# A change to a kernel

A Trainium2 kernel in Tile for eight cores. Each change is traced through the code before it is run; then its result is given, and at the end why.

## The inputs

From the reference program:

~~~python
D_MODEL = 1024
BATCH = 1
SEQ = 1024
DEPTH = 1
HEAD_DIM = 64
BLOCK_Q = 128
N_SB_HEADS = 4
DIL_PATTERNS = ((128, 1), (512, 4), (2048, 16))
N_DIL_GROUPS = len(DIL_PATTERNS)
N_DIL_HEADS = 4
N_FOX_HEADS = 4
N_DIFF_HEADS = 4
DIFF_QK_DIM = HEAD_DIM // 2
N_BRANCH = 4
BRANCH_WIDTH = 4 * HEAD_DIM
D_FF = 4 * D_MODEL
RMS_EPS = 1e-6
N_ALIBI = N_DIL_GROUPS * N_DIL_HEADS + N_DIFF_HEADS
SB_W = N_SB_HEADS * HEAD_DIM
DIL_W = N_DIL_GROUPS * N_DIL_HEADS * HEAD_DIM
FOX_W = N_FOX_HEADS * HEAD_DIM
DIFF_QK_W = N_DIFF_HEADS * 2 * DIFF_QK_DIM
DIFF_V_W = N_DIFF_HEADS * HEAD_DIM
GATE_W = N_BRANCH * D_MODEL
SPLIT_SIZES = (SB_W,) * 3 + (DIL_W,) * 3 + (FOX_W,) * 3 + (N_FOX_HEADS,) + (DIFF_QK_W, DIFF_QK_W, DIFF_V_W) + (GATE_W,)
D_IN = sum(SPLIT_SIZES)
SPLIT_OFFSETS = tuple(sum(SPLIT_SIZES[:i + 1]) for i in range(len(SPLIT_SIZES) - 1))
kernel_name = 'hybrid_gated_four_mixer_decoder'
_drawn_inputs = setup_float32
def setup_float32(seed: int = 0) -> dict:
    key = jax.random.key(0)
    ks = jax.random.split(key, 16)
    nrm = lambda k, shape, scale: jax.random.normal(k, shape, jnp.float32) * scale
    return {
        'x': nrm(ks[0], (BATCH, SEQ, D_MODEL), 1.0),
        'mix_norm_g': 1.0 + nrm(ks[1], (DEPTH, D_MODEL), 0.05),
        'w_in': nrm(ks[2], (DEPTH, D_MODEL, D_IN), D_MODEL ** -0.5),
        'b_forget': jax.random.uniform(ks[3], (DEPTH, N_FOX_HEADS), jnp.float32, 1.0, 4.0),
        'lambda_q1': nrm(ks[4], (DEPTH, DIFF_QK_DIM), 0.1),
        'lambda_k1': nrm(ks[5], (DEPTH, DIFF_QK_DIM), 0.1),
        'lambda_q2': nrm(ks[6], (DEPTH, DIFF_QK_DIM), 0.1),
        'lambda_k2': nrm(ks[7], (DEPTH, DIFF_QK_DIM), 0.1),
        'diff_norm_g': 1.0 + nrm(ks[8], (DEPTH, HEAD_DIM), 0.05),
        'w_branch': nrm(ks[9], (DEPTH, N_BRANCH, BRANCH_WIDTH, D_MODEL), BRANCH_WIDTH ** -0.5),
        'w_out': nrm(ks[10], (DEPTH, D_MODEL, D_MODEL), D_MODEL ** -0.5),
        'mlp_norm_g': 1.0 + nrm(ks[11], (DEPTH, D_MODEL), 0.05),
        'w_up': nrm(ks[12], (DEPTH, D_MODEL, D_FF), D_MODEL ** -0.5),
        'w_down': nrm(ks[13], (DEPTH, D_FF, D_MODEL), D_FF ** -0.5),
        'final_norm_g': 1.0 + nrm(ks[14], (D_MODEL,), 0.05),
    }
def setup_float32(seed=0):
    import zlib
    import numpy as np
    out = dict(_drawn_inputs(seed))
    spreads = {}
    factors = {'lambda_k1': 3.351, 'lambda_q2': 6.506, 'lambda_k2': 6.227, 'diff_norm_g': 2.957}
    for name, (base, spread) in spreads.items():
        noise = np.random.default_rng([zlib.crc32(name.encode()), seed]).standard_normal(out[name].shape)
        drawn = base * np.exp(spread * noise) if base else spread * noise
        out[name] = __import__('jax').numpy.asarray(drawn.astype(out[name].dtype))
    for name, factor in factors.items():
        out[name] = (out[name] * factor).astype(out[name].dtype)
    return out
def setup_inputs():
    return {k: jnp.asarray(v).astype(jnp.bfloat16) for k, v in setup_float32(0).items()}
~~~

## The kernel

This version passes the check below. Parts that the changes do not touch are left out, as marked.

~~~python
import numpy as np
import ml_dtypes
from concourse import mybir, bass
from concourse.replica_groups import get_dma_mask_from_physical, logical_to_physical_core_id
from concourse.libnrt import PhysicalAddress
AF = mybir.ActivationFunctionType
AL = mybir.AluOpType
AX = mybir.AxisListType
BF = mybir.dt.bfloat16
# ... lines 10 to 17 stand in the diff
def _masks():
    out = np.zeros((2, 128, len(MASKS), 128), np.float32)
    a = np.arange(128)
    row, col = a[:, None], a[None, :]
    for r in range(2):
        def put(n, v):
            out[r, :, MI[n], :] = v
        def neg(ok):
            return np.where(ok, 0.0, NEG)
        d0s, d0t = [], []
        for o in range(2):
            kr = r if o == 0 else 1 - r
            dS = 2 * (row - col) + r - kr
            dT = -2 * (row - col) + r - kr
            put(f"SC{o}", neg(dS >= 0))
            put(f"TC{o}", neg(dT >= 0))
            put(f"ST{o}", (dT > 0).astype(np.float32))
            put(f"SN{o}", neg(dT > 0))
            kk = np.arange(-64, 128)[None, :]
            dd = 2 * (row - kk) + r - kr
            d0s.append(neg((dd >= 0) & (dd <= 128)))
            qq = np.arange(0, 192)[None, :]
            dd = 2 * (qq - row) + r - kr
            d0t.append(neg((dd >= 0) & (dd <= 128)))
        out[r, :, MI["D0S"]:MI["D0S"] + 3, :] = np.concatenate(d0s, 1).reshape(128, 3, 128)
        out[r, :, MI["D0T"]:MI["D0T"] + 3, :] = np.concatenate(d0t, 1).reshape(128, 3, 128)
        put("D1Sd", neg(row >= col))
        put("D1Sp", neg(col >= row))
        put("D1Td", neg(col >= row))
        put("D1Tp", neg(row >= col))
        put("D2S", neg((row // 64 == col // 64) & (row >= col)))
        put("D2T", neg((row // 64 == col // 64) & (col >= row)))
        put("UGE", -(row >= col).astype(np.float32))
        put("UXO", -(2 * row + 1 - r >= 2 * col + r).astype(np.float32))
        put("UOX", -(2 * row + r >= 2 * col + 1 - r).astype(np.float32))
        put("MONE", -np.ones((128, 128)))
    return _bf(out.reshape(2, 128, -1))
def _pieces(v):
    v = np.asarray(v, np.float64)
    hi = v.astype(ml_dtypes.bfloat16).astype(np.float64)
    mid = (v - hi).astype(ml_dtypes.bfloat16).astype(np.float64)
    lo = (v - hi - mid).astype(ml_dtypes.bfloat16).astype(np.float64)
    return [hi, mid, lo]
def _augs():
    q = np.zeros((8, 7, 6, 512))
    k = np.zeros((8, 7, 8, 512))
    i = np.arange(512)
    cls1 = np.concatenate([c + 2 * np.arange(256) for c in range(2)])
    cls2 = np.concatenate([c + 8 * np.arange(64) for c in range(8)])
# ... lines 67 to 91 left out
def kernel(tc, ins, outs):
    nc = tc.nc
    pe, act, dve, pool, sp = nc.tensor, nc.scalar, nc.vector, nc.gpsimd, nc.sync
    ET = mybir.EngineType
    GROUP = [list(range(8))]
    c_mask = nc.inline_tensor(_masks(), name="c_mask")
    c_id = nc.inline_tensor(_bf(np.eye(128)), name="c_id")
# ... lines 99 to 102 left out
    c_ab = nc.inline_tensor(np.array([[[-1.0, 0.0]], [[0.0, -1.0]]], np.float32), name="c_ab")
    w_in = ins["w_in"][0].rearrange("(k p) c -> p k c", p=128)
    DS = 32 ** -0.5
    with tc.sbuf_pool(name="cst", bufs=1) as cp, tc.sbuf_pool(name="main", bufs=1) as mp, \
            tc.psum_pool(name="ps", bufs=1) as pp:
        def bank(shape, dt=F32, name="T", tag="T"):
            return pp.tile(shape, dt, name=name, tag=tag, bufs={"T": 3, "O": 1, "gp": 2, "S": 2}[tag])
        def mt(shape, dt, name, off, bufs=1, tag=None):
            return mp.tile(shape, dt, name=name, tag=tag or name, bufs=bufs, offset=int(off * KB))
        xt = mt([128, 4, 1024], BF, "xt", 0)
        idt = cp.tile([128, 128], BF, name="idt")
        ident = idt[:]
# ... lines 115 to 121 stand in the diff
        act.dma_start(out=idt[:], in_=c_id[:, :])
        xv = ins["x"][0].rearrange("(j i r) d -> r j i d", r=2, i=128)
        for j in range(4):
            sp.dma_start(out=xt[:, j, :], in_=xv[bass.ds(pr, 1), j].rearrange("o i d -> (o i) d"))
        def wcol(dst, base):
            sp.dma_start(out=dst, in_=w_in[:, :, bass.ds(ph * 64 + base, 64)])
        for s, base in enumerate((512, 2304, 3584, 4356)):
            wcol(WV[:, :, s * 64:(s + 1) * 64], base)
        sp.dma_start(out=WV[:, :, 256:257], in_=w_in[:, :, bass.ds(ph + 3840, 1)])
        bases = (0, 3072, 256, 3328, 768, 3844, 1536, 4100, 1024, 1280, 1792, 2048, 2560, 2816)
        for s in (2, 3, 6, 7, 0, 1, 4, 5, 8, 9, 10, 11, 12, 13):
            wcol(W[:, :, s, :], bases[s])
        bfg = cp.tile([128, 1], BF, name="bfg")
        sp.dma_start(out=bfg[:], in_=ins["b_forget"][0:1, bass.ds(ph, 1)].broadcast_to([128, 1]))
        fc = cp.tile([128, 132], F32, name="fc")
        sp.dma_start(out=fc[:], in_=c_f[:, :])
# ... lines 138 to 146 stand in the diff
        sp.dma_start(out=KA[64:71].rearrange("p s c -> p (s c)"),
                     in_=c_ak[bass.ds(pid, 1)].rearrange("o p f -> (o p) f"))
        mk = cp.tile([128, len(MASKS), 128], BF, name="mk")
        def M(n, w=1):
            return mk[:, MI[n]:MI[n] + w, :].rearrange("p m c -> p (m c)")
        lamv = cp.tile([128, 4, 32], BF, name="lamv")
        for n, nm_ in enumerate(("lambda_q1", "lambda_k1", "lambda_q2", "lambda_k2")):
            sp.dma_start(out=lamv[:, n, :], in_=ins[nm_][0:1, :].broadcast_to([128, 32]))
        dg = cp.tile([128, 64], BF, name="dg")
        sp.dma_start(out=dg[:], in_=ins["diff_norm_g"][0:1, :].broadcast_to([128, 64]))
        g2T = cp.tile([128, 8], BF, name="g2T")
        sp.dma_start(out=g2T[:], in_=ins["mlp_norm_g"][0].rearrange("(k p) -> p k", p=128))
        xl = cp.tile([128, 1024], BF, name="xl")
        xlv = ins["x"][0].rearrange("(c i r) d -> c r i d", r=2, i=64)
        for p in range(2):
            sp.dma_start(out=xl[p * 64:(p + 1) * 64, :],
                         in_=xlv[bass.ds(pid, 1), p].rearrange("o i d -> (o i) d"))
        ar = act.partition_id()
# ... lines 165 to 168 left out
        def spin(n):
            for m in range(n):
                pe.matmul(bank([128, 512], name="spin", tag=("O", "gp")[m % 2])[:], lhsT=zero[:, 0:128], rhs=zero[:], start=True, stop=True)
# ... lines 172 to 182 left out
        hT = mt([128, 8, 512], BF, "hT", 34.25)
# ... lines 184 to 194 left out
        def scale(t):
# ... lines 196 to 236 left out
        def zstep(S):
            j0 = S % 4
# ... lines 239 to 246 left out
        act.activation(KA[0:64, 0, :], ps[64:128, :], AF.Copy)
        ps = proj(3, "S")
        dve.tensor_copy(KA[0:64, 2, :], ps[0:64, :])
        dve.tensor_copy(KA[0:64, 1, :], ps[64:128, :])
        moves = [(KA[0:64, 3:6, :], KA[0:64, 0:3, :]), (SBK[:, 1, :], SBK[:, 0, :]),
                 (Vt[:, 4:8], Vt[:, 0:4]), (fl[:, 4:8], fl[:, 0:4])]
        with tc.collective(replica_groups=GROUP, shared_outs=[m[0] for m in moves], sems=1, stream="pair") as cc:
            for arm in tc.SwitchCoreId([ET.Pool], n=512):
                peer = logical_to_physical_core_id(arm.logical ^ 1, arm.node_id_4)
                pa = PhysicalAddress.from_phys(peer, node_id=arm.node_id_4)
                mask = get_dma_mask_from_physical(int(arm) % 128, peer)
                for dst, src in moves:
                    cc.remote_dma(dst, src, remote_sem=cc.sems[0], pid=pa.pnc, routing_id=pa.rid, dma_engine_mask=mask)
            cc.wait_inc(cc.sems[0], 16 * len(moves), acquire=[m[0] for m in moves])
        ps = proj(0)
        act.activation(SBQ[:], ps[0:64, :], AF.Copy, scale=0.125)
# ... lines 263 to 269 stand in the diff
        dve.tensor_scalar(QA[32:64, 2, :], ps[96:128, :], DS, None, AL.mult)
        zstep(0)
        zstep(1)
        ps = proj(4)
        dve.tensor_scalar(QA[0:64, 4, :].rearrange("p (c m) -> p c m", c=2), perm(ps[0:64, :], 2), 0.125, None, AL.mult)
        dve.tensor_scalar(QA[0:64, 5, :].rearrange("p (c m) -> p c m", c=8), perm(ps[64:128, :], 8), 0.125, None, AL.mult)
# ... lines 276 to 278 left out
        pool.tensor_scalar(nbf[:], bfg[:], -1.0, None, AL.mult)
        fsp = cp.tile([128, 8], F32, name="fsp")
        act.activation(fsp[:], fl[:], AF.Softplus, scale=-1.0, bias=nbf[:])
        ps = proj(5)
        dve.tensor_copy(KA[0:64, 6, :].rearrange("p (c m) -> p c m", c=2), perm(ps[0:64, :], 2))
        dve.tensor_copy(KA[0:64, 7, :].rearrange("p (c m) -> p c m", c=8), perm(ps[64:128, :], 8))
# ... lines 285 to 318 left out
        wbr = mt([128, 2, 4, 1024], BF, "wbr", 142.75)
# ... lines 320 to 324 left out
        sp.dma_start(out=wo[:], in_=ins["w_out"][0].rearrange("(k p) d -> p k d", p=128))
        g3 = cp.tile([128, 1024], BF, name="g3")
        sp.dma_start(out=g3[:], in_=ins["final_norm_g"].rearrange("(o d) -> o d", o=1).broadcast_to([128, 1024]))
        wupv = ins["w_up"][0].rearrange("(k p) (f c) -> f p k c", p=128, c=512)
        wdnv = ins["w_down"][0].rearrange("(f q p) d -> f p q d", p=128, q=4)
        wup, wdn = [None] * 8, [None] * 8
        for f, off in ((5, 158.75), (6, 166.75), (0, 0), (1, 8), (2, 16), (3, 24), (4, 58.25)):
# ... lines 332 to 335 left out
        for j in range(1, 4):
            w = 512 - 128 * j
            pool.tensor_tensor(sp2[:, off2[j]:off2[j] + w], spt[:, j, 0:w], spt[:, 4 + j, 0:w], AL.add)
        lp = cp.tile([128, 2, 32], F32, name="lp")
        pool.tensor_tensor(lp[:], lamv[:, 0:4:2, :], lamv[:, 1:4:2, :], AL.mult)
        ls = cp.tile([128, 2], F32, name="ls")
        dve.tensor_reduce(ls[:], lp[:], AX.X, AL.add)
        le = cp.tile([128, 2], F32, name="le")
        act.activation(le[:], ls[:], AF.Exp)
        nlam = cp.tile([128, 1], F32, name="nlam")
        pool.tensor_tensor(nlam[:], le[:, 1:2], le[:, 0:1], AL.subtract)
        pool.tensor_scalar(nlam[:], nlam[:], -0.2, None, AL.add)
        dg8 = cp.tile([128, 64], F32, name="dg8")
        pool.tensor_scalar(dg8[:], dg[:], 0.8, None, AL.mult)
        nm = cp.tile([128, 6, 4], BF, name="nm")
        nmp = cp.tile([128, 3, 2, 2], BF, name="nmp")
# ... lines 352 to 358 stand in the diff
                pe.matmul(mr[0:1, j * 128:(j + 1) * 128], lhsT=nm[:, slot, j:j + 1], rhs=ident, start=True, stop=True)
            return mr
# ... lines 361 to 384 stand in the diff
        def smax_dil():
            for j in range(4):
                S = bank([128, 512], name="S", tag="S")
                f0 = 0 if j else 64
                view = S[:, 0:384].rearrange("p (o c) -> p o c", o=2)[:, :, f0:192]
                keys = KA[0:71, 2:6:3, :][:, :, max(0, 128 * j - 64):128 * j + 128]
# ... lines 391 to 410 stand in the diff
            act.activation(mrow[:], m0[0:1, :], AF.Copy)
            m1 = maxrow(4)
            dve.tensor_tensor(mrow[:].rearrange("o (m c) -> o m c", c=2), mrow[:].rearrange("o (m c) -> o m c", c=2),
                              m1[0:1, :].rearrange("o (c m) -> o m c", c=2), AL.min)
            m2 = maxrow(5)
            dve.tensor_tensor(mrow[:].rearrange("o (m c) -> o m c", c=8), mrow[:].rearrange("o (m c) -> o m c", c=8),
                              m2[0:1, :].rearrange("o (c m) -> o m c", c=8), AL.min)
            dve.tensor_copy(QA[64:65, 3, :], mrow[:])
            act.activation(QA[64:65, 4, :].rearrange("o (c m) -> o c m", c=2), perm(mrow[:], 2), AF.Copy)
            dve.tensor_copy(QA[64:65, 5, :].rearrange("o (c m) -> o c m", c=8), perm(mrow[:], 8))
        def newP():
            return mt([128, 512], BF, "PT", 97.75, bufs=5)
        def pv_dense(O, P, S, mix, n):
            j0 = S % 4
# ... lines 425 to 459 stand in the diff
                    pe.matmul(T[:, 0:w], lhsT=M(tri), rhs=spt[:, 4 * o2 + j0, 0:w], start=False, stop=j0 == 3 and o2 == 1)
                for j2 in range(j0 + 1, 4):
# ... lines 462 to 479 stand in the diff
            def score1(b):
                w = 256 if b % 2 == 0 else 128
# ... lines 482 to 497 stand in the diff
                if s < 8:
                    j0 = s % 4
                    w = 192 if j0 < 3 else 128
                    pe.matmul(D[0:65, j0 * 128:j0 * 128 + w], lhsT=Vt[:, s, 1, 0:65], rhs=P[:, 0:w],
                              start=s == 0, stop=False, skip_group_check=True)
                    return
                b = s - 8
                c, mb = b // 2, b % 2
                w = 256 if mb == 0 else 128
                od1 = D[0:65, :].rearrange("v (m c) -> v c m", c=2)
                od2 = D[0:65, :].rearrange("v (m c) -> v c m", c=8)
                pe.matmul(od1[:, c, mb * 128:mb * 128 + w], lhsT=V12[:, 0, b, 0:65], rhs=P[:, 0:w],
# ... lines 510 to 518 stand in the diff
                    if k == 7:
                        act.activation(G[:, :, d, :], gp[:].rearrange("p (s i) -> p s i", s=8), AF.Tanh, scale=0.5)
                    if k % 2 == 1:
# ... lines 522 to 576 stand in the diff
            pool.tensor_tensor(dss[:], dss[:], mhalf[:, 0:4], AL.pow)
            yield
# ... lines 579 to 671 stand in the diff
        st = cp.tile([128, 8], F32, name="st")
        scr = mt([128, 1024], BF, "scr", 100.75)
        def resid(half):
            c = slice(half * 512, half * 512 + 512)
# ... lines 676 to 700 stand in the diff
            act.activation(scr[:, c], x1[:, c], AF.Square, accum_out=st[:, half:half + 1])
        dve.tensor_tensor(st[:, 2:3], st[:, 0:1], st[:, 1:2], AL.add)
        dve.tensor_scalar(st[:, 2:3], st[:, 2:3], 1.0 / 1024, 1e-6, AL.mult, AL.add)
# ... lines 704 to 718 stand in the diff
        for n, c in enumerate((slice(0, 512), slice(512, 768), slice(768, 1024))):
            for f in range(8):
                for q in range(4):
                    pe.matmul(dn[n][:], lhsT=aT[:, f, q, :], rhs=wdn[f][:, q, c],
                              start=f == 0 and q == 0, stop=f == 7 and q == 3)
            dve.scalar_tensor_tensor(x1[:, c], dn[n][:], st[:, 3:4], x1[:, c], AL.mult, AL.add)
            act.activation(scr[:, c], x1[:, c], AF.Square, accum_out=st[:, 4 + n:5 + n])
            dve.tensor_tensor(x1[:, c], x1[:, c], g3[:, c], AL.mult)
        dve.tensor_reduce(st[:, 7:8], st[:, 4:7], AX.X, AL.add)
        dve.tensor_scalar(st[:, 7:8], st[:, 7:8], 1.0 / 1024, 1e-6, AL.mult, AL.add)
        pool.tensor_tensor(st[:, 7:8], st[:, 7:8], mhalf[:, 0:1], AL.pow)
        parts = [slice(c * 256, c * 256 + 256) for c in range(4)]
        for n, c in enumerate(parts):
            if n % 2 == 0:
                dve.tensor_scalar(of[:, c], x1[:, c], st[:, 7:8], None, AL.mult)
# ... lines 734 to 737 left out
        with tc.collective(replica_groups=GROUP, shared_outs=[og[:]], sems=4) as cc:
            for arm in tc.SwitchCoreId([ET.Pool], n=512):
# ... lines 740 to 742 left out
                mask = get_dma_mask_from_physical(int(arm) % 128, root)
                for n, c in enumerate(parts):
                    cc.remote_dma(og[:, rank, c], of[:, c], remote_sem=cc.sems[n], pid=pa.pnc, routing_id=pa.rid,
                                  dma_engine_mask=mask)
                if rank == 0:
# ... lines 748 to 751 left out
                    for n, c in enumerate(parts):
                        cc.wait_inc(cc.sems[n], total, acquire=[og[:, :, c]])
# ... lines 754 to 758 left out
~~~

## The check

Each version is built for the chip and then run in the instruction-level simulator with its race detector on. The run must end, and the outputs must be finite and agree with the reference within bounds. A version can fail by a data race, a semaphore race, a deadlock, NaN or inf, wrong values, a read of memory that it has not written, or a refusal by the build. The simulator fills memory that was never written with NaN and refuses most reads of bytes that still belong to an earlier tile. Tile gives a tile its slot at its first write; tiles of one tag take their slots in the order in which the code first writes them, while other ready work may be reordered; a deadlock over slots is found when the kernel is built. The race detector takes semaphore waits and drains, with what follows from them, as order. Queue order serves between TensorE's matmuls and transposes, except in the row-tile case below; on another engine it does not order a compute instruction's write after an earlier compute instruction's read, whatever the distance. It also counts as data races, when nothing orders them, two engines on one PSUM bank and 32-partition quadrant, reads included; two matmuls from different row tiles of one tiling mode into one bank and quadrant; and two Pool instructions in which different Q7 cores both read or both write the same 16 partitions, the cores being counted from each operand's start partition. A wait on an engine's compute instruction covers its earlier compute instructions. Most reads of SBUF or PSUM bytes last written under another tensor's name are refused, padding included.

## Change 1, to the kernel above

~~~diff
--- before.py
+++ after.py
@@ -10,8 +10,9 @@
 F32 = mybir.dt.float32
 NEG = -1.0e30
 KB = 1024
-MASKS = ["SC0", "SC1", "TC0", "TC1", "ST0", "ST1", "SN0", "SN1", "D0S", "D0S_", "D0S__", "D0T", "D0T_", "D0T__",
-         "D1Sp", "D1Sd", "D1Td", "D1Tp", "D2S", "D2T", "UGE", "UOX", "UXO", "MONE"]
+MASKS = ["Z0", "Z1", "Z2", "SC0", "Z3", "Z4", "Z5", "SC1", "TC0", "TC1", "ST0", "ST1", "SN0", "SN1",
+         "D0S", "D0S_", "D0S__", "D0T", "D0T_", "D0T__", "D1Sp", "D1Sd", "D1Td", "D1Tp", "D2T", "D2S",
+         "UGE", "UOX", "UXO", "MONE"]
 MI = {n: i for i, n in enumerate(MASKS)}
 def _bf(a):
     return np.asarray(a, dtype=np.float32).astype(ml_dtypes.bfloat16)
@@ -115,7 +116,8 @@
         gT = cp.tile([128, 8], BF, name="gT")
         W = mt([128, 8, 14, 64], BF, "W", 16)
         WV = mt([128, 8, 257], BF, "WV", 30)
-        WG = mt([128, 8, 1024], BF, "WG", 42.25)
+        WG = mt([128, 8, 768], BF, "WG", 42.25)
+        WG2 = mt([128, 8, 256], BF, "WG2", 54.25)
         pid = sp.partition_id()
         pr, ph = pid % 2, pid // 2
         act.dma_start(out=gT[:], in_=ins["mix_norm_g"][0].rearrange("(k p) -> p k", p=128))
@@ -138,9 +140,9 @@
         identf, upper = fc[:, 0:128], fc[0:4, 128:132]
         ab = cp.tile([4, 2], F32, name="ab")
         sp.dma_start(out=ab[:], in_=c_ab[bass.ds(pr, 1)].rearrange("a o c -> (a o) c").broadcast_to([4, 2]))
-        QA = mt([128, 6, 512], BF, "QA", 66.25)
-        SBQ = mt([64, 512], BF, "SBQ", 72.25)
-        KA = mt([128, 8, 512], BF, "KA", 73.25)
+        QA = mt([128, 6, 512], BF, "QA", 74.25)
+        SBQ = mt([64, 512], BF, "SBQ", 80.25)
+        KA = mt([128, 8, 512], BF, "KA", 66.25)
         SBK = mt([64, 2, 512], BF, "SBK", 81.25)
         sp.dma_start(out=QA[64:71].rearrange("p s c -> p (s c)"),
                      in_=c_aq[bass.ds(pid, 1)].rearrange("o p f -> (o p) f"))
@@ -263,7 +265,8 @@
         dve.tensor_scalar(QA[0:64, 0, :], ps[64:128, :], 0.125, None, AL.mult)
         act.dma_start(out=mk[:].rearrange("p m c -> p (m c)"),
                       in_=c_mask[bass.ds(ar % 2, 1)].rearrange("o p f -> (o p) f"))
-        act.dma_start(out=WG[:], in_=w_in[:, :, bass.ds((ar // 2) * 1024 + 4612, 1024)])
+        act.dma_start(out=WG[:], in_=w_in[:, :, bass.ds((ar // 2) * 1024 + 4612, 768)])
+        act.dma_start(out=WG2[:], in_=w_in[:, :, bass.ds((ar // 2) * 1024 + 5380, 256)])
         ps = proj(2)
         dve.tensor_scalar(QA[0:64, 3, :], ps[0:64, :], 0.125, None, AL.mult)
         dve.tensor_scalar(QA[0:32, 1, :], ps[64:96, :], DS, None, AL.mult)
@@ -352,7 +355,16 @@
         mrow = cp.tile([1, 512], F32, name="mrow")
         Y = mt([128, 4, 4, 64], BF, "Y", 118.75)
         rec = cp.tile([128, 4, 4], F32, name="rec")
-        G = mt([128, 8, 8, 64], BF, "G", 102.75)
+        G = mt([128, 8, 6, 64], BF, "G", 102.75)
+        junk = cp.tile([128, 512], BF, name="junk")
+        tm = cp.tile([128, 4], F32, name="tm")
+        MZ = M("Z0", 8).rearrange("p (o c) -> p o c", o=2)
+        def masked_max(out, scores, mask, init=3.0e38):
+            n = [int(v) for v in scores.shape[1:]]
+            jk = junk[:, 0:int(np.prod(n))]
+            if len(n) == 2:
+                jk = jk.rearrange("p (a b) -> p a b", a=n[0])
+            dve.tensor_tensor_reduce(jk, scores, mask, -1.0, init, AL.add, AL.min, out)
         def maxrow(slot):
             mr = bank([1, 512], name="mr")
             for j in range(4):
@@ -361,24 +373,24 @@
         def smax_dense(slot, ks):
             for j in range(4):
                 w = (j + 1) * 128
+                m = MZ[:, :, 512 - w:512]
                 S = None
                 for o in range(2):
                     if S is None or j >= 2:
                         S, c = bank([128, 512], name="S", tag="S"), 0
                     k0 = (ks + 3 * o) * 512
                     pe.matmul(S[:, c:c + w], lhsT=QA[0:71, slot, j * 128:(j + 1) * 128], rhs=KF[0:71, k0:k0 + w],
-                              start=c == 0, stop=False, skip_group_check=True)
+                              start=c == 0, stop=o == 1 or j >= 2, skip_group_check=True)
                     c += w
-                    pe.matmul(S[:, c - 128:c], lhsT=ident, rhs=M(f"SC{o}"), start=False, stop=o == 1 or j >= 2,
-                              skip_group_check=True)
-                    if j >= 2:
-                        dve.tensor_reduce(nmp[:, slot, j - 2, o:o + 1], S[:, 0:c], AX.X, AL.max, negate=True)
-                    elif o == 1:
-                        dve.tensor_reduce(nm[:, slot, j:j + 1], S[:, 0:c], AX.X, AL.max, negate=True)
+                    if j < 2:
+                        if o == 1:
+                            masked_max(nm[:, slot, j:j + 1], S[:, 0:c].rearrange("p (o c) -> p o c", o=2), m)
+                    elif o == 0:
+                        masked_max(tm[:, j:j + 1], S[:, 0:w], m[:, 0])
                     else:
-                        continue
-                    yield
-            dve.tensor_tensor(nm[:, slot, 2:4], nmp[:, slot, :, 0], nmp[:, slot, :, 1], AL.min)
+                        masked_max(nm[:, slot, j:j + 1], S[:, 0:w], m[:, 1], tm[:, j:j + 1])
+                    if j >= 2 or o == 1:
+                        yield
         def setmax(slot):
             mr = maxrow(slot)
             act.activation(QA[64:65, slot, :], mr[0:1, :], AF.Copy)
@@ -391,20 +403,17 @@
                 mask = M("D0S", 3).rearrange("p (o c) -> p o c", o=2)[:, :, f0:192]
                 pe.matmul(view, lhsT=QA[0:71, 3, j * 128:(j + 1) * 128], rhs=keys, start=True, stop=False,
                           skip_group_check=True)
-                pe.matmul(view, lhsT=ident, rhs=mask, start=False, stop=False, skip_group_check=True)
                 pe.matmul(S[:, 384:512], lhsT=QA[0:71, 5, j * 128:(j + 1) * 128],
-                          rhs=KA[0:71, 7, j * 128:(j + 1) * 128], start=False, stop=False, skip_group_check=True)
-                pe.matmul(S[:, 384:512], lhsT=ident, rhs=M("D2S"), start=False, stop=True, skip_group_check=True)
-                dve.tensor_reduce(nm[:, 3, j:j + 1], view, AX.XY, AL.max, negate=True)
-                dve.tensor_reduce(nm[:, 5, j:j + 1], S[:, 384:512], AX.X, AL.max, negate=True)
+                          rhs=KA[0:71, 7, j * 128:(j + 1) * 128], start=False, stop=True, skip_group_check=True)
+                masked_max(nm[:, 3, j:j + 1], view, mask)
+                masked_max(nm[:, 5, j:j + 1], S[:, 384:512], M("D2S"))
                 yield
                 c, b = j // 2, j % 2
                 w = (b + 1) * 128
                 S = bank([128, 512], name="S", tag="S")
                 pe.matmul(S[:, 0:w], lhsT=QA[0:71, 4, j * 128:(j + 1) * 128],
-                          rhs=KA[0:71, 6, c * 256:c * 256 + w], start=True, stop=False)
-                pe.matmul(S[:, 0:w], lhsT=ident, rhs=M("D1Sp", 2)[:, 256 - w:256], start=False, stop=True)
-                dve.tensor_reduce(nm[:, 4, j:j + 1], S[:, 0:w], AX.X, AL.max, negate=True)
+                          rhs=KA[0:71, 6, c * 256:c * 256 + w], start=True, stop=True)
+                masked_max(nm[:, 4, j:j + 1], S[:, 0:w], M("D1Sp", 2)[:, 256 - w:256])
                 yield
         def setmax_dil():
             m0 = maxrow(3)
@@ -425,35 +434,36 @@
             for j in range(j0, 4):
                 pe.matmul(O[:, j, 0:n], lhsT=P[:, (j - j0) * 128:(j - j0 + 1) * 128], rhs=Vt[:, S, mix, 0:n],
                           start=S == 0 and j == j0, stop=False, skip_group_check=True)
-        def pipelined(n, score, value):
-            pend = []
+        pend = []
+        def drain(n):
+            while len(pend) > n:
+                pend.pop(0)()
+        def pipelined(n, score, value, done=None):
             for S in range(n):
-                pend.append(score(S))
-                if S >= 2:
-                    value(S - 2, pend[S - 2])
+                P = score(S)
+                pend.append(lambda S=S, P=P: value(S, P))
+                if S == n - 1 and done is not None:
+                    pend.append(done)
+                drain(3)
                 yield
-            value(n - 2, pend[n - 2])
-            value(n - 1, pend[n - 1])
-            yield
-        def attn_dense(slot, ks, mix, O):
+        def attn_dense(slot, ks, mix, O, done):
             def score(S):
                 j0 = S % 4
                 w = 512 - 128 * j0
                 T = bank([128, 512])
                 pe.matmul(T[:, 0:w], lhsT=KA[0:71, ks + 3 * (S // 4), j0 * 128:(j0 + 1) * 128],
-                          rhs=QA[0:71, slot, j0 * 128:512], start=True, stop=False)
-                pe.matmul(T[:, 0:128], lhsT=ident, rhs=M(f"TC{S // 4}"), start=False, stop=True)
+                          rhs=QA[0:71, slot, j0 * 128:512], start=True, stop=True)
+                dve.tensor_tensor(T[:, 0:128], T[:, 0:128], M(f"TC{S // 4}"), AL.add)
                 P = newP()
                 act.activation(P[:, 0:w], T[:, 0:w], AF.Exp)
                 return P
-            return pipelined(8, score, lambda S, P: pv_dense(O(), P, S, mix, 65))
-        def attn_sb(O):
+            return pipelined(8, score, lambda S, P: pv_dense(O(), P, S, mix, 65), done)
+        def attn_sb(O, done):
             def score(S):
                 j0 = S % 4
                 w = 512 - 128 * j0
                 T = bank([128, 512])
                 pe.matmul(T[:, 0:w], lhsT=SBKf[:, S * 128:(S + 1) * 128], rhs=SBQ[:, j0 * 128:512], start=True, stop=False)
-                pe.matmul(T[:, 0:128], lhsT=ident, rhs=M(f"SN{S // 4}"), start=False, stop=False)
                 o = S // 4
                 for o2 in range(2):
                     tri = "UGE" if o2 == o else "UXO" if o == 0 else "UOX"
@@ -462,18 +472,19 @@
                     w2 = 512 - 128 * j2
                     pe.matmul(T[:, (j2 - j0) * 128:w], lhsT=M("MONE"), rhs=sp2[:, off2[j2]:off2[j2] + w2],
                               start=False, stop=j2 == 3)
+                dve.tensor_tensor(T[:, 0:128], T[:, 0:128], M(f"SN{S // 4}"), AL.add)
                 P = newP()
                 act.activation(P[:, 0:w], T[:, 0:w], AF.Exp)
                 return P
-            return pipelined(8, score, lambda S, P: pv_dense(O(), P, S, 0, 64))
-        def attn_dil(OD):
+            return pipelined(8, score, lambda S, P: pv_dense(O(), P, S, 0, 64), done)
+        def attn_dil(OD, done):
             def score0(S):
                 j0, o = S % 4, S // 4
                 w = 192 if j0 < 3 else 128
                 T = bank([128, 512])
                 pe.matmul(T[:, 0:w], lhsT=KA[0:71, 2 + 3 * o, j0 * 128:(j0 + 1) * 128],
-                          rhs=QA[0:71, 3, j0 * 128:j0 * 128 + w], start=True, stop=False)
-                pe.matmul(T[:, 0:w], lhsT=ident, rhs=M("D0T", 3)[:, o * 192:o * 192 + w], start=False, stop=True)
+                          rhs=QA[0:71, 3, j0 * 128:j0 * 128 + w], start=True, stop=True)
+                dve.tensor_tensor(T[:, 0:w], T[:, 0:w], M("D0T", 3)[:, o * 192:o * 192 + w], AL.add)
                 P = newP()
                 act.activation(P[:, 0:w], T[:, 0:w], AF.Exp)
                 return P
@@ -482,16 +493,15 @@
                 T = bank([128, 512])
                 pe.matmul(T[:, 0:w], lhsT=KA[0:71, 6, b * 128:(b + 1) * 128], rhs=QA[0:71, 4, b * 128:b * 128 + w],
                           start=True, stop=False, skip_group_check=True)
-                pe.matmul(T[:, 0:w], lhsT=ident, rhs=M("D1Td", 2)[:, 0:w], start=False, stop=False, skip_group_check=True)
                 pe.matmul(T[:, 256:384], lhsT=KA[0:71, 7, b * 128:(b + 1) * 128], rhs=QA[0:71, 5, b * 128:(b + 1) * 128],
-                          start=False, stop=False, skip_group_check=True)
-                pe.matmul(T[:, 256:384], lhsT=ident, rhs=M("D2T"), start=False, stop=True, skip_group_check=True)
+                          start=False, stop=True, skip_group_check=True)
                 P = newP()
-                if w == 256:
-                    act.activation(P[:, 0:384], T[:, 0:384], AF.Exp)
-                else:
-                    act.activation(P[:, 0:128], T[:, 0:128], AF.Exp)
-                    act.activation(P[:, 256:384], T[:, 256:384], AF.Exp)
+                dst, src, cap = P[:, 0:384], T[:, 0:384], M("D1Td", 3)
+                if w == 128:
+                    dst, src = (v[:, 0:512].rearrange("p (a c) -> p a c", a=2)[:, :, 0:128] for v in (P, T))
+                    cap = mk[:, MI["D1Td"]:MI["D1Td"] + 3:2, :]
+                dve.tensor_tensor(src, src, cap, AL.add)
+                act.activation(dst, src, AF.Exp)
                 return P
             def value(s, P):
                 D = OD()
@@ -510,9 +520,9 @@
                           start=False, stop=False, skip_group_check=True)
                 pe.matmul(od2[:, 2 * b:2 * b + 2, :], lhsT=V12[:, 1, b, 0:65], rhs=P[:, 256:384],
                           start=False, stop=b == 3, skip_group_check=True)
-            return pipelined(12, lambda s: score0(s) if s < 8 else score1(s - 8), value)
+            return pipelined(12, lambda s: score0(s) if s < 8 else score1(s - 8), value, done)
         def gates():
-            for d in range(8):
+            for d in range(6):
                 gp = bank([128, 512], name="gate", tag="gp")
                 for k in range(8):
                     pe.matmul(gp[:], lhsT=WG[:, k, d * 128:(d + 1) * 128], rhs=hT[:, k, :], start=k == 0, stop=k == 7)
@@ -522,55 +532,60 @@
                         yield
         gate = gates()
         class Lazy:
-            def __init__(self, shape, name):
-                self.a, self.t = (shape, name), None
+            def __init__(self, shape, name, tag="O"):
+                self.a, self.t = (shape, name, tag), None
             def __call__(self):
                 if self.t is None:
-                    self.t = bank(self.a[0], name=self.a[1], tag="O")
+                    self.t = bank(self.a[0], name=self.a[1], tag=self.a[2])
                 return self.t
-        def run(main, side=None, every=1, fill=1):
+        def fill(n):
+            for _ in range(n):
+                next(gate, None)
+        def run(main, sides, fills):
             for n, _ in enumerate(main):
-                if side is not None:
+                fill(int(fills[n]))
+                for side in sides:
                     next(side, None)
-                if n % every == 0:
-                    for _ in range(fill):
-                        next(gate, None)
-            if side is not None:
+            for side in sides:
                 for _ in side:
                     pass
         def bc(ap):
             return ap.unsqueeze(2).broadcast_to([128, 4, 64])
-        run(smax_dense(1, 1), fill=2)
+        def smax_then_set(slot, ks):
+            yield from smax_dense(slot, ks)
+            setmax(slot)
+            yield
+        run(smax_dense(1, 1), [], "112211")
         vtp = bank([128, 4, 128], BF, name="vtp")
         for b in range(4):
             pe.transpose(vtp[:, b, :], VT[:, b * 128:(b + 1) * 128], ident)
         setmax(1)
         dve.tensor_copy(V12[:, 0, :, 0:64], vtp[:, :, 0:64])
         dve.tensor_copy(V12[:, 1, :, 0:64], vtp[:, :, 64:128])
-        next(gate, None)
-        next(gate, None)
-        O1 = Lazy([128, 4, 66], "O1")
-        run(attn_dense(1, 1, 3, O1), smax_dense(2, 1), every=4)
+        fill(1)
         df = cp.tile([128, 4, 64], F32, name="df")
-        setmax(2)
-        dve.reciprocal(rec[:, 0, :], O1()[:, :, 64])
-        dve.tensor_tensor(df[:], O1()[:, :, 0:64], bc(rec[:, 0, :]), AL.mult)
-        next(gate, None)
-        O2 = Lazy([128, 4, 66], "O2")
-        run(attn_dense(2, 1, 3, O2), smax_dense(0, 0), every=4)
-        setmax(0)
         df2 = cp.tile([128, 4, 64], F32, name="df2")
         dss = cp.tile([128, 4], F32, name="dss")
-        next(gate, None)
-        next(gate, None)
-        def diff_tail():
+        O1 = Lazy([128, 4, 66], "O1")
+        O2 = Lazy([128, 4, 66], "O2")
+        OF = Lazy([128, 4, 66], "OF")
+        OD = Lazy([66, 512], "OD", "gp")
+        OS = Lazy([128, 4, 66], "OS")
+        def done1():
+            dve.reciprocal(rec[:, 0, :], O1()[:, :, 64])
+            dve.tensor_tensor(df[:], O1()[:, :, 0:64], bc(rec[:, 0, :]), AL.mult)
+        def done2():
             dve.reciprocal(rec[:, 1, :], O2()[:, :, 64])
             dve.tensor_scalar(rec[:, 1, :], rec[:, 1, :], nlam[:], None, AL.mult)
             dve.tensor_tensor(df2[:], O2()[:, :, 0:64], bc(rec[:, 1, :]), AL.mult)
+        def diff_tail():
+            yield
+            yield
+            yield
             yield
             dve.tensor_tensor(df[:], df[:], df2[:], AL.add)
             yield
-            dve.tensor_tensor(df2[:], df[:], df[:], AL.mult)
+            pool.tensor_tensor(df2[:], df[:], df[:], AL.mult)
             yield
             dve.tensor_reduce(dss[:], df2[:], AX.X, AL.add)
             dve.tensor_scalar(dss[:], dss[:], 1.0 / 64, 1e-6, AL.mult, AL.add)
@@ -579,93 +594,113 @@
             dve.tensor_tensor(df[:], df[:], bc(dss[:]), AL.mult)
             yield
             dve.tensor_tensor(Y[:, :, 3, :], df[:], dg8[:].unsqueeze(1).broadcast_to([128, 4, 64]), AL.mult)
-            yield
-        OF = Lazy([128, 4, 66], "OF")
-        dtail = diff_tail()
-        side = smax_dil()
-        for n, _ in enumerate(attn_dense(0, 0, 2, OF)):
-            next(dtail, None)
-            next(side, None)
-            if n % 2 == 0:
-                next(gate, None)
-        for _ in side:
-            pass
-        setmax_dil()
-        dve.reciprocal(rec[:, 3, :], OF()[:, :, 64])
-        dve.tensor_tensor(Y[:, :, 2, :], OF()[:, :, 0:64], bc(rec[:, 3, :]), AL.mult)
-        for _ in range(4):
-            next(gate, None)
-        OD = Lazy([66, 512], "OD")
-        run(attn_dil(OD), every=2)
+        def donef():
+            dve.reciprocal(rec[:, 3, :], OF()[:, :, 64])
+            dve.tensor_tensor(Y[:, :, 2, :], OF()[:, :, 0:64], bc(rec[:, 3, :]), AL.mult)
         odS = mt([65, 512], F32, "odS", 120.75)
-        dve.tensor_copy(odS[:], OD()[0:65, :])
-        for _ in gate:
-            pass
-        GR = mt([128, 8, 8, 64], BF, "GR", 110.75)
+        def doned():
+            dve.tensor_copy(odS[:], OD()[0:65, :])
+        run(attn_dense(1, 1, 3, O1, done1), [smax_then_set(2, 1)], "01010110")
+        fill(1)
+        run(attn_dense(2, 1, 3, O2, done2), [smax_then_set(0, 0)], "01010110")
+        fill(1)
+        run(attn_dense(0, 0, 2, OF, donef), [smax_dil(), diff_tail()], "10101001")
+        fill(24)
+        GR = mt([128, 8, 6, 64], BF, "GR", 110.75)
         with tc.collective(replica_groups=GROUP, shared_outs=[GR[:]], sems=1) as cc:
             inc = cc.remote_dma_broadcast_einops(GR[:], G[:], remote_sem=cc.sems[0], rearrange="R p S d i -> S p R d i")
             cc.wait_inc(cc.sems[0], inc, acquire=[GR[:]])
+        for f, off in ((0, 42.25), (1, 66.25)):
+            wdn[f] = mt([128, 4, 1024], BF, f"wdn{f}", off)
         yp = [bank([128, 512], BF, name="yp", tag="S") for t in range(2)]
-        ysT = mt([128, 8, 2, 64], BF, "ysT", 34.25)
+        ysT = mt([128, 8, 2, 64], BF, "ysT", 122.75)
         def ytrans(t):
             for j in range(4):
                 pe.transpose(yp[t][:, j * 128:(j + 1) * 128], Y[:, j, 2 * t:2 * t + 2, :].rearrange("p u c -> p (u c)"), ident)
             dve.tensor_copy(ysT[:, :, t, :], yp[t][:].rearrange("p (s i) -> p s i", s=8))
-        OS = Lazy([128, 4, 66], "OS")
-        for n, _ in enumerate(attn_sb(OS)):
-            if n == 1:
-                ytrans(1)
-            if n == 3:
-                ot = bank([128, 4, 66], name="ot", tag="gp")
-                for j in range(4):
-                    pe.transpose(ot[:, j, 0:65], odS[:, j * 128:(j + 1) * 128], identf[0:65, 0:65])
-                dve.reciprocal(rec[:, 2, :], ot[:, :, 64])
-                dve.tensor_tensor(Y[:, :, 1, :], ot[:, :, 0:64], bc(rec[:, 2, :]), AL.mult)
+        sb, dil = attn_sb(OS, None), attn_dil(OD, doned)
+        next(sb)
+        setmax_dil()
+        for c in "sddsddsdddsdddsdds":
+            next(sb if c == "s" else dil)
+        for f in range(2):
+            sp.dma_start(out=wdn[f][:], in_=wdnv[f])
+        ytrans(1)
+        next(sb)
+        drain(2)
+        ot = bank([128, 4, 66], name="ot", tag="gp")
+        for j in range(4):
+            pe.transpose(ot[:, j, 0:65], odS[:, j * 128:(j + 1) * 128], identf[0:65, 0:65])
+        dve.reciprocal(rec[:, 2, :], ot[:, :, 64])
+        dve.tensor_tensor(Y[:, :, 1, :], ot[:, :, 0:64], bc(rec[:, 2, :]), AL.mult)
+        drain(0)
         dve.tensor_copy(Y[:, :, 0, :], OS()[:, :, 0:64])
         ytrans(0)
         yr = mt([128, 2, 8, 64], BF, "yr", 124.75)
         with tc.collective(replica_groups=GROUP, shared_outs=[yr[:]], sems=1) as cc:
             inc = cc.remote_dma_broadcast_einops(yr[:], ysT[:], remote_sem=cc.sems[0], rearrange="R p S t i -> S p t R i")
             cc.wait_inc(cc.sems[0], inc, acquire=[yr[:]])
+        G2 = mt([128, 8, 2, 64], BF, "G2", 88.75)
+        GR2 = mt([128, 8, 2, 64], BF, "GR2", 116.75)
+        for d in range(2):
+            gp = bank([128, 512], name="gate", tag="gp")
+            for k in range(8):
+                pe.matmul(gp[:], lhsT=WG2[:, k, d * 128:(d + 1) * 128], rhs=hT[:, k, :], start=k == 0, stop=k == 7)
+            act.activation(G2[:, :, d, :], gp[:].rearrange("p (s i) -> p s i", s=8), AF.Tanh, scale=0.5)
+        with tc.collective(replica_groups=GROUP, shared_outs=[GR2[:]], sems=1) as cc:
+            inc = cc.remote_dma_broadcast_einops(GR2[:], G2[:], remote_sem=cc.sems[0], rearrange="R p S d i -> S p R d i")
+            cc.wait_inc(cc.sems[0], inc, acquire=[GR2[:]])
         wup[7] = mt([128, 8, 512], BF, "wup7", 34.25)
-        sp.dma_start(out=wup[7][:], in_=wupv[7])
-        for f, off in enumerate((88.75, 42.25, 50.25, 66.25, 74.25, 142.75, 150.75, 126.75)):
+        for f, off in ((2, 88.75), (3, 50.25), (4, 74.25), (5, 142.75), (6, 150.75), (7, 126.75)):
             wdn[f] = mt([128, 4, 1024], BF, f"wdn{f}", off)
             sp.dma_start(out=wdn[f][:], in_=wdnv[f])
-        spin(12)
+            if f == 2:
+                sp.dma_start(out=wup[7][:], in_=wupv[7])
         mT = [bank([128, 4, 128], name="mT", tag="S") for _ in range(2)]
-        xo = [bank([128, 512], name="xo", tag="gp") for _ in range(2)]
         mS = mt([128, 8, 128], BF, "mS", 122.75)
-        def fold(n, half, gb):
+        def branch(t, d0, nd, outs_):
+            for d in range(nd):
+                for h in range(4):
+                    for u in range(2):
+                        c = (d0 + d) * 128
+                        o, first = outs_[u]
+                        pe.matmul(o[:, :, d, :], lhsT=wbr[u * 64:(u + 1) * 64, t, h, c:c + 128],
+                                  rhs=yr[u * 64:(u + 1) * 64, t, 2 * h:2 * h + 2, :],
+                                  start=first and h == 0 and d == 0, stop=h == 3, skip_group_check=True)
+        def gating(gate_, o, nd):
+            gb = mt([128, 2, nd * 64], BF, f"gb{nd}", 96.75 if nd == 4 else 100.75, bufs=4)
+            dve.scalar_tensor_tensor(gb[:], gate_.rearrange("p r d i -> p r (d i)"), 1.0,
+                                     o.rearrange("p r d i -> p r (d i)"), AL.add, AL.mult)
+            return gb
+        def fold(n, d0, nd, gb, first):
+            half, dd = d0 // 4, d0 % 4
             for r in range(2):
-                pe.matmul(mT[half][:, :, r * 64:(r + 1) * 64], lhsT=ident, rhs=gb[:, r],
-                          start=n == 0 and r == 0, stop=n == 3, skip_group_check=True)
+                pe.matmul(mT[half][:, dd:dd + nd, r * 64:(r + 1) * 64], lhsT=ident, rhs=gb[:, r],
+                          start=first and r == 0, stop=n == 3, skip_group_check=True)
             if n == 3:
-                act.activation(mS[:, half * 4:half * 4 + 4, :], mT[half][:], AF.Copy, scale=0.5)
+                act.activation(mS[:, d0:d0 + nd, :], mT[half][:, dd:dd + nd, :], AF.Copy, scale=0.5)
+        bA = [bank([128, 2, 4, 64], name="bp", tag="O" if n == 3 else "T") for n in range(4)]
+        bB = [bank([128, 2, 2, 2, 64], name="bq", tag="gp") for u in range(2)]
+        branch(0, 0, 4, [(bA[0], True), (bA[1], True)])
+        gA = [gating(GR[:, 2 * n:2 * n + 2, 0:4, :], bA[n][:], 4) for n in range(2)]
+        branch(1, 0, 4, [(bA[2], True), (bA[3], True)])
+        gA += [gating(GR[:, 2 * n:2 * n + 2, 0:4, :], bA[n][:], 4) for n in range(2, 4)]
+        for t in range(2):
+            branch(t, 4, 2, [(bB[u][:, t], t == 0) for u in range(2)])
+        bC = [bank([128, 2, 2, 2, 64], name="bq", tag="T") for u in range(2)]
+        for t in range(2):
+            branch(t, 6, 2, [(bC[u][:, t], t == 0) for u in range(2)])
+        gB = [gating(GR[:, 2 * n:2 * n + 2, 4:6, :], bB[n % 2][:, n // 2], 2) for n in range(4)]
+        for n in range(4):
+            fold(n, 0, 4, gA[n], n == 0)
+        for n in range(4):
+            fold(n, 4, 2, gB[n], n == 0)
+        gC = [gating(GR2[:, 2 * n:2 * n + 2, :, :], bC[n % 2][:, n // 2], 2) for n in range(4)]
+        xo = [bank([128, 512], name="xo", tag=tg) for tg in ("T", "O")]
         def wout(half, ks):
             for k in ks:
                 pe.matmul(xo[half][:], lhsT=mS[:, k, :], rhs=wo[:, k, half * 512:(half + 1) * 512],
                           start=k == 0, stop=k == 7)
-        gbs = []
-        for half in range(2):
-            for t in range(2):
-                bp = [bank([128, 2, 4, 64], name="bp", tag="T" if u == 0 or t == 0 else "O") for u in range(2)]
-                for d in range(4):
-                    for h in range(4):
-                        for u in range(2):
-                            c = (half * 4 + d) * 128
-                            pe.matmul(bp[u][:, :, d, :], lhsT=wbr[u * 64:(u + 1) * 64, t, h, c:c + 128],
-                                      rhs=yr[u * 64:(u + 1) * 64, t, 2 * h:2 * h + 2, :],
-                                      start=h == 0 and d == 0, stop=h == 3, skip_group_check=True)
-                for g in gbs:
-                    fold(*g)
-                gbs = []
-                for u in range(2):
-                    n = 2 * t + u
-                    gb = mt([128, 2, 256], BF, "gb", 96.75, bufs=2)
-                    dve.scalar_tensor_tensor(gb[:], GR[:, 2 * n:2 * n + 2, half * 4:half * 4 + 4, :].rearrange("p r d i -> p r (d i)"),
-                                             1.0, bp[u][:].rearrange("p r d i -> p r (d i)"), AL.add, AL.mult)
-                    gbs.append((n, half, gb))
         x1b = mt([128, 1024], BF, "x1b", 118.75)
         x1 = mt([128, 1024], F32, "x1", 110.75)
         h2T = mt([128, 8, 128], BF, "h2T", 120.75)
@@ -676,25 +711,37 @@
             dve.tensor_tensor(x1b[:, c], xo[half][:], xl[:, c], AL.add)
         hps = {}
         def flip(half):
-            hps[half] = hp = bank([128, 4, 128], BF, name="hp")
+            hps[half] = hp = bank([128, 4, 128], BF, name="hp", tag="gp")
             for k in range(4):
                 pe.transpose(hp[:, k, :], x1b[:, (half * 4 + k) * 128:(half * 4 + k + 1) * 128], ident)
         def h2(half):
             k4 = slice(half * 4, half * 4 + 4)
             dve.tensor_tensor(h2T[:, k4, :], hps[half][:], g2T[:, k4].unsqueeze(2).broadcast_to([128, 4, 128]), AL.mult)
+        ups = {}
+        def up(f, ks):
+            if f not in ups:
+                ups[f] = bank([128, 4, 128], name="ups")
+            for q in range(4):
+                for k in ks:
+                    pe.matmul(ups[f][:, q, :], lhsT=wup[f][:, k, q * 128:(q + 1) * 128], rhs=h2T[:, k, :],
+                              start=k == 0 and q == 0, stop=k == 7 and q == 3, skip_group_check=True)
         wout(0, range(4))
-        for g in gbs:
-            fold(*g)
-        wout(1, range(4))
-        wout(0, range(4, 8))
+        wout(1, range(2))
+        for n in range(4):
+            fold(n, 6, 2, gC[n], False)
+        wout(0, range(4, 6))
+        wout(1, range(2, 4))
+        wout(0, range(6, 8))
         resid(0)
         wout(1, range(4, 7))
         flip(0)
         wout(1, range(7, 8))
         h2(0)
         resid(1)
+        up(0, range(4))
         flip(1)
         h2(1)
+        up(1, range(4))
         for half in range(2):
             c = slice(half * 512, half * 512 + 512)
             dve.tensor_tensor(x1[:, c], xo[half][:], xl[:, c], AL.add)
@@ -704,15 +751,9 @@
         dve.reciprocal(st[:, 3:4], st[:, 2:3])
         aT = mt([128, 8, 4, 128], BF, "aT", 102.75)
         for f in range(8):
-            ups = bank([128, 4, 128], name="ups")
-            order = [(q, k) for q in range(4) for k in range(8)]
-            if f == 0:
-                order = [(q, k) for g in range(2) for q in range(4) for k in range(4 * g, 4 * g + 4)]
-            for n, (q, k) in enumerate(order):
-                pe.matmul(ups[:, q, :], lhsT=wup[f][:, k, q * 128:(q + 1) * 128], rhs=h2T[:, k, :],
-                          start=n == 0, stop=n == 31, skip_group_check=True)
+            up(f, range(4, 8) if f < 2 else range(8))
             rl = mt([128, 4, 128], BF, "rl", 98.75, bufs=2)
-            act.activation(rl[:], ups[:], AF.Relu)
+            act.activation(rl[:], ups[f][:], AF.Relu)
             dve.tensor_tensor(aT[:, f], rl[:], rl[:], AL.mult)
         dn = [bank([128, 512], name="dn", tag="gp"), bank([128, 256], name="dn", tag="gp"), bank([128, 256], name="dn", tag="O")]
         of = mt([128, 1024], BF, "of", 118.75, tag="x1b")
~~~

### Trace

1. Hunks in order.
   - MASKS grows from 24 to 30 names; Z0–Z5 are new, D2T and D2S swap.
   - WG splits into WG (768 columns) and WG2 (256).
   - KA moves to 66.25 KB, QA to 74.25, SBQ to 80.25.
   - The gate load is split in two.
   - G shrinks to six chunks; `junk`, `tm` and `masked_max` are new, and the max passes drop their mask matmuls.
   - The attention scores take their mask by a VectorE add in PSUM.
   - `pend` becomes shared, with `drain`.
   - Gates run for 6 chunks, OD moves to tag gp, and closing work goes into `done` callbacks.
   - sb and dil interleave; G2/GR2 and their collective are new; wdn0, wdn1 and ysT move.
   - Branch/fold/wout are re-cut over tags T, O, gp, S; `up` starts early.

2. Masks. `out` starts as zeros, so Z names hold zeros. `M("Z0", 8)` covers Z0 Z1 Z2 SC0 Z3 Z4 Z5 SC1, viewed as [128, 2, 512]. For j=0, columns 384:512 are SC0 and SC1; for j=3 all 512 are three zero blocks and SC. This equals the removed add on `S[:, c - 128:c]`. D0S and D0T stay three wide; D1Sp, D1Sd stay adjacent; D1Td, D1Tp, D2T are adjacent, as `M("D1Td", 3)` needs. `3:2` stepping picks D1Td and D2T.

3. `masked_max`: value is min of -(score + mask), from 3.0e38, which fp32 holds. That is the negated max. At j≥2 the first half goes to fp32 `tm`, the second starts from `tm[:, j:j + 1]`, written one instruction before on VectorE; Tile waits for that dependency. One PSUM input, one SBUF input: legal by the Trainium skill's PSUM page, which permits a single PSUM tensor input. For `view` at j=0 the shape is [2, 128], so jk takes 256 columns; at j=1 it is 384, within 512. Could the builder refuse a bf16 minimum in `nm`? It is a selection, not a sum; the removed code also put a maximum there. The builder's treatment of this instruction form is not printed. `nmp` is now never accessed, which makes no read of unwritten bytes.

4. Flags in smax. j=1: two 256-column matmuls in one bank, first with start, second without. Start cleared the whole bank's bits, so the second overwrites. In smax_dil, columns 384:512 likewise follow the view's start. No stale sum arises.

5. Masks in PSUM. `dve.tensor_tensor(T[:, 0:128], T[:, 0:128], M(...), AL.add)` writes fp32 to PSUM, legal on VectorE, after the group's last matmul; ACT then reads. No matmul follows the add, so `has_written` is irrelevant. Bank-level dependencies put PE, DVE and ACT in order. score1 with w=128: src is columns 0:128 and 256:384, both written; 128:256 is untouched and unread.

6. Queue `pend`. After run 1's trip 7 there are five entries; drain(3) leaves v6, v7, done1. Run 2 trips 0, 1, 2 pop them; trip 3 pops O2's first value, after done1 has read O1, so the single O bank passes on in order. P tiles: at most three pending plus the new one, four of five slots. Run 3 pops done2 at trip 2; diff_tail spends its first four calls (trips 0–3) yielding and reads df2 at trip 4. Order holds.

7. Sides. smax_dense yields 1+1+2+2 = 6, matching "112211". smax_then_set sets the row at its seventh call inside eight trips. smax_dil yields eight. Gates: the visible `if k % 2 == 1` yields four per chunk, 24 for six chunks, and `fill(24)` ends them before OD takes a gp bank.

8. Interleave. The string has six s and twelve d; with one s before and one after, eight and twelve. setmax_dil precedes the first d. After the last of the string pend holds v11, doned, sb6; `next(sb)` pops v11, `drain(2)` pops doned, so odS is written before `ot` reads it. gp holds OD and ot: two.

9. SBUF bytes. KA 66.25–74.25, QA to 80.25, SBQ to 81.25, then SBK. WG to 54.25, WG2 to 58.25. G 102.75–108.75; GR 110.75–116.75; GR2 to 118.75; Y to 120.75; odS to 122.75; ysT to 124.75; yr to 126.75. gb4 96.75–100.75, gb2 to 102.75, before scr, rl and aT. wdn1 over KA is first written after the last dil score; wdn0 over WG after the gates; wdn3 over WG2 after its matmuls; wup7 over hT likewise. wdn2 over G2 waits for the send. Earlier tenants at 88.75 and 122.75 are in left-out lines; Tile orders releases. The constant pool grows about 2.5 KiB; its total cannot be formed.

10. Does SP block anything? wdn5 at 142.75 and wdn6 at 150.75 wait for wbr, read later by `branch`. Those matmuls need yr, wbr and gates, none loaded behind wdn5 on SP; wup7 is queued ahead. No cycle.

11. PSUM endgame. bA takes T×3 and O; bB gp×2; bC's two T slots come from bA[0], bA[1], whose gatings are emitted earlier. xo takes T after bA[2] and O after bA[3]; ups0 and ups1 follow bC; hp follows bB in gp; mT follows yp in S. Row tiles: each bank of bA, bB, bC gets one u only, so rows 0–63 and 64–127 never share a bank. bB: start at t=0 alone; t=1 finds clear bits and overwrites.

12. Fold. mT[1] starts with d0=4, n=0; d0=6 has first=False and untouched columns, clear bits, so n=0 overwrites and later n add. mS 4–5 is read by `wout(0, range(4, 6))` after that copy; 6–7 after the last fold. wout(1) covers 0–1, 2–3, 4–6, 7. up(0) does k 0–3 then 4–7, one start.

13. Gates. WG2's base is 4612+768 = 5380. GR2 chunk d is global 6+d, matching fold d0=6 and branch d0=6. GR's `2n:2n+2` remains the two cores of branch n. The G2 collective comes third on every core, so all meet in the same order.

14. Forecast. No step found a fault. The riskiest new access is the `tensor_tensor_reduce` with bf16 accumulator, closed as far as printed by it being a minimum with fp32 partial `tm`. The residual risk is a builder refusal or hidden earlier tenants. A pass is expected.

Verdict before the run: it passes the check (chance of passing: 77 in 100).

### Result

The version passed the check.

## Why change 1 passed

A near version produced NaN or inf:

~~~text
concourse.bass_interp.WorkerFailure: Worker process crashed during simulation: 1 (exit code 1), 2 (exit code 1), 3 (exit code 1), 4 (exit code 1), 5 (exit code 1), 6 (exit code 1)
Worker 1 raised bass_rust.NonfiniteError: dt.float32@T_3008_set:[[512, 128], [1, 192]]_acted has 2075 nonfinite elements, 8.443196614583332%
(The other workers' errors are in this exception's `raised`, and on stderr.)
~~~

From that version to this one (the hunks that bear on the fault; 4 others are left out):

~~~diff
--- before.py
+++ after.py
@@ -26,6 +26,4 @@
         def neg(ok):
             return np.where(ok, 0.0, NEG)
-        def cap(ok):
-            return np.where(ok, -NEG, 0.0)
         d0s, d0t = [], []
         for o in range(2):
@@ -42,13 +40,13 @@
             qq = np.arange(0, 192)[None, :]
             dd = 2 * (qq - row) + r - kr
-            d0t.append(cap((dd >= 0) & (dd <= 128)))
+            d0t.append(neg((dd >= 0) & (dd <= 128)))
         out[r, :, MI["D0S"]:MI["D0S"] + 3, :] = np.concatenate(d0s, 1).reshape(128, 3, 128)
         out[r, :, MI["D0T"]:MI["D0T"] + 3, :] = np.concatenate(d0t, 1).reshape(128, 3, 128)
         put("D1Sd", neg(row >= col))
         put("D1Sp", neg(col >= row))
-        put("D1Td", cap(col >= row))
-        put("D1Tp", cap(row >= col))
+        put("D1Td", neg(col >= row))
+        put("D1Tp", neg(row >= col))
         put("D2S", neg((row // 64 == col // 64) & (row >= col)))
-        put("D2T", cap((row // 64 == col // 64) & (col >= row)))
+        put("D2T", neg((row // 64 == col // 64) & (col >= row)))
         put("UGE", -(row >= col).astype(np.float32))
         put("UXO", -(2 * row + 1 - r >= 2 * col + r).astype(np.float32))
@@ -487,7 +485,7 @@
                 pe.matmul(T[:, 0:w], lhsT=KA[0:71, 2 + 3 * o, j0 * 128:(j0 + 1) * 128],
                           rhs=QA[0:71, 3, j0 * 128:j0 * 128 + w], start=True, stop=True)
+                dve.tensor_tensor(T[:, 0:w], T[:, 0:w], M("D0T", 3)[:, o * 192:o * 192 + w], AL.add)
                 P = newP()
                 act.activation(P[:, 0:w], T[:, 0:w], AF.Exp)
-                dve.tensor_tensor(P[:, 0:w], P[:, 0:w], M("D0T", 3)[:, o * 192:o * 192 + w], AL.min)
                 return P
             def score1(b):
@@ -630,4 +628,5 @@
         ytrans(1)
         next(sb)
+        drain(2)
         ot = bank([128, 4, 66], name="ot", tag="gp")
         for j in range(4):
~~~

The easiest place to break is the order of mask and exponential in `score0`. The row maximum comes from masked scores only (`masked_max(nm[:, 3, j:j + 1], view, mask)`), so a forbidden key may score far above it. This version adds the mask first: `dve.tensor_tensor(T[:, 0:w], T[:, 0:w], M("D0T", 3)[:, o * 192:o * 192 + w], AL.add)` precedes `act.activation(P[:, 0:w], T[:, 0:w], AF.Exp)`. A forbidden score becomes about -1e30 and its exponential is zero.

The near version took `AF.Exp` of the raw bank and clipped `P` afterwards by `AL.min` with a `cap` of 0 or 1e30. Its message names a T tile with 128 rows of 192 columns, the width of `score0` for `j0 < 3`; 2075 of 24576 is the printed 8.44%. The exponential overflowed there. The minimum would have made those entries zero, but the message shows that the simulator refuses nonfinite values as the activation produces them. That rule comes from the message. On a chip the clip would likely have hidden them (not run).

The near version also lacked `drain(2)`. Without it `pend` still holds `doned` when `ot` is built, so the transposes of `odS` would be issued before its writer. The passing version has the line; that second fault was not reached.

The trace in hindsight. The forecast was right. Step 5 came nearest: it placed the add before the exponential and asked about legality, flags and engine order, but not about overflow. Step 8 correctly closed the `odS` order through `drain(2)`. Step 14 called the `tensor_tensor_reduce` riskiest; the near run points to the exponential instead.

Step 13 is false: "The G2 collective comes third on every core". The printed order is the pair exchange, `GR`, `yr`, then `GR2`, so it is fourth; it is third only among the broadcasts. Step 1's "wdn0, wdn1 and ysT move" is short: `wdn2` goes from 50.25 to 88.75 and `wdn3` from 66.25 to 50.25. Step 3's "written one instruction before on VectorE" does not hold where `smax_dense` runs as a side: it yields between writing `tm` and reading it, and the next trip's score emits its mask add on VectorE in between; what makes the read safe is the dependency that Tile tracks.

The pass settles step 3's builder doubt, and steps 9 and 14's unformed pool total and unseen earlier tenants, which rested on left-out lines.

To carry over. When a mask moves out of the score matmul while the row maximum covers allowed keys only, check that it is applied before the exponential, since a clip afterwards comes too late for a check on the activation's own output. When closing work goes into a shared delayed queue, count that the queue is drained before its result is read.
